# A change to a kernel

A Trainium2 kernel in raw Bass. Each change is traced through the code before it is run; then its result is given, and at the end why.

## The inputs

From the reference program:

~~~python
D_MODEL = 1024
BATCH = 1
SEQ = 256
DEPTH = 2
CTX_LEN = 256
GRID_W = 64
CHUNK = 64
CONV_W = 5
EPS = 1e-6
SSD_HEAD_DIM = 64
SSD_INNER = D_MODEL
SSD_HEADS = SSD_INNER // SSD_HEAD_DIM
SSD_GROUPS = 2
SSD_STATE = 128
SSD_CONV_DIM = SSD_INNER + 2 * SSD_GROUPS * SSD_STATE
GLA_HEADS = 4
GLA_KEY = D_MODEL // 2
GLA_VAL = D_MODEL
GLA_DK = GLA_KEY // GLA_HEADS
GLA_DV = GLA_VAL // GLA_HEADS
GLA_GATE_RANK = 16
GLA_GATE_NORM = 16.0
GDN_DK = 128
GDN_DV = 128
GDN_QK_HEADS = D_MODEL // GDN_DK
GDN_V_HEADS = 2 * GDN_QK_HEADS
GDN_KEY = GDN_QK_HEADS * GDN_DK
GDN_VAL = GDN_V_HEADS * GDN_DV
GDN_CONV_DIM = 2 * GDN_KEY + GDN_VAL
D_FF = ((8 * D_MODEL + 3 * 256 - 1) // (3 * 256)) * 256
EV_SPLITS = (SSD_INNER, SSD_CONV_DIM, SSD_HEADS, SSD_HEADS,
             GLA_KEY, GLA_KEY, GLA_VAL, GLA_VAL, GLA_GATE_RANK, GLA_GATE_RANK)
EV_IN = sum(EV_SPLITS)
EV_OUT = SSD_INNER + GLA_VAL
OD_IN = sum(OD_SPLITS)
OD_OUT = GDN_VAL
~~~

The reference program's inputs, by name, type and shape:

~~~text
x: float32 [1, 256, 1024]
c: float32 [1, 1024]
ctx: float32 [1, 256, 1024]
c_ctx: float32 [1024]
mod_w: float32 [2, 1024, 6144]
mod_b: float32 [2, 6144]
norm_mix: float32 [2, 1024]
norm_ffn: float32 [2, 1024]
ffn_w1: float32 [2, 1024, 2816]
ffn_w3: float32 [2, 1024, 2816]
ffn_w2: float32 [2, 2816, 1024]
ev_w_in: float32 [1, 1024, 5696]
ssd_conv_w: float32 [1, 5, 1536]
ssd_conv_b: float32 [1, 1536]
ssd_dt_bias: float32 [1, 2, 16]
ssd_a_log: float32 [1, 2, 16]
ssd_d: float32 [1, 16]
ssd_norm: float32 [1, 1024]
gla_gate_w: float32 [1, 2, 16, 512]
gla_gate_b: float32 [1, 2, 512]
gla_norm: float32 [1, 256]
ev_w_out: float32 [1, 2048, 1024]
od_w_in: float32 [1, 1024, 6208]
gdn_conv_w: float32 [1, 5, 4096]
gdn_dt_bias: float32 [1, 2, 16]
gdn_a_log: float32 [1, 2, 16]
gdn_norm: float32 [1, 128]
od_w_out: float32 [1, 2048, 1024]
final_norm: float32 [1024]
~~~

## The kernel

This version passes the check below. Parts that the changes do not touch are left out, as marked.

~~~python
from contextlib import ExitStack
import numpy as np
import concourse.bass as bass
from concourse import mybir
P = 128
F32 = mybir.dt.float32
ALU = mybir.AluOpType
ACT = mybir.ActivationFunctionType
AX_X = mybir.AxisListType.X
D = 1024
KC = D // P
CTX = 256
LAT = 256
T = CTX + LAT
# ... lines 15 to 32 left out
GDN_DK = 128
GDN_DV = 128
V_H = 16
CB = 256
RING = 3
LEV = 7
XBC_T = (D + 2 * SSD_G * P) // P
EV = {"z": 0, "xbc": 1024, "dt": 2560, "q": 2592, "k": 3104, "v": 3616, "r": 4640, "gl": 5664}
OD = {"q": 0, "k": 1024, "v": 2048, "z": 4096, "ab": 6144}
DIRS = (0, 1)
# ... lines 43 to 54 left out
NROW = 144
# ... lines 56 to 94 left out
def gdn_masks():
# ... lines 96 to 102 left out
    for ty in range(2):
        for h in range(2):
            d = h ^ ty
            rows = slice(64 * h, 64 * h + 64)
            out[rows, ty, rows] = beyond[d]
            out[rows, 2 + ty, rows] = incl[d]
            out[rows, 4 + ty, rows] = inner[d]
            out[rows, 6, 64 * ty:64 * ty + 64] = incl[d]
            out[rows, 7, 64 * ty:64 * ty + 64] = span[d]
    return out
MOD_FIRST = 4
# ... lines 114 to 120 stand in the diff
class Plan:
    def __init__(self):
# ... lines 123 to 181 left out
def pack_weights(w):
    slots = []
    def put(mat, r0, kc, c0, cols):
        a = np.zeros((P, KC * CB), mat.dtype)
        part = mat[r0:r0 + kc * P, c0:c0 + cols].reshape(kc, P, cols).transpose(1, 0, 2)
        a[:, :kc * cols] = part.reshape(P, kc * cols)
        slots.append(a)
    def wide(mat, c0, n, kcs=(KC,)):
# ... lines 190 to 251 left out
def backbone(nc, x_in, w_in, cols_in, rows_in, gate_in, const_in, out):
    plan = make_plan()
    ctx = ExitStack()
    with ctx:
        def sb(name, shape):
            name += "_sb"
            return ctx.enter_context(nc.sbuf_tensor(name, shape, F32))
        def sem(name):
            return ctx.enter_context(nc.semaphore(name))
        xT = sb("xT", [P, KC, T])
# ... lines 262 to 265 left out
        rows = sb("rows", [1, NROW])
        mod = sb("mod", [P, 2, 48, 2])
        gain = sb("gain", [P, 2, 2, KC, 2])
        wide = sb("wide", [P, 3, T])
        small = sb("small", [P, 1024])
        gl_tmp = sb("gl_tmp", [P, T])
# ... lines 272 to 276 left out
        extra = sb("extra", [P, 3072])
        psum = ctx.enter_context(nc.psum_tensor("psum", [P, 8, 512], F32))
# ... lines 279 to 282 left out
        def cl(name, i=0, n=1):
            return cols[:, COLS[name][0] + i:COLS[name][0] + i + n]
# ... lines 285 to 293 left out
        ident, ones, le, ge, gt, lt = (cm(n) for n in ("ident", "ones", "le", "ge", "gt", "lt"))
# ... lines 295 to 299 left out
        stat = small[:, 224:256]
# ... lines 301 to 352 left out
        z1 = area(arena, 16384, 2, 2 * D)
        o1 = hT[:, :, :].rearrange("p a b -> p (a b)").rearrange("p (a b) -> p a b", a=2)
        mixT1 = area(arena, 0, 16, LAT)
        das = area(small, 256, 8, V_H)
# ... lines 357 to 364 left out
        g_vn = area(ws, 8704, 4, P)
        gdn_mask = const[:, CI["msk0"]:CI["msk0"] + GDN_MASKS, :]
        spare = const[:, CI["msk0"] + GDN_MASKS:CI["pick"], :].rearrange("p a b -> p (a b)")
        g_vs = area(spare, 0, 4, P)
# ... lines 369 to 411 left out
        def level_bank(u):
# ... lines 413 to 418 stand in the diff
            return (item_banks(n)[1], n % 4 // 2 * 256) if n < 8 else (item_banks(n)[1], 0)
# ... lines 420 to 426 stand in the diff
            if i < 8:
# ... lines 428 to 445 left out
        def chunk(c):
            s, cc = c // 4, c % 4
            ty, ab = cc // 2, (0, 1, 1, 0)[cc]
# ... lines 449 to 456 left out
        def paired(a, j):
            at = j // 2 * CTX
            if j % 2:
                return a[:, at + 64:at + 192]
            return a[:, at:at + CTX].rearrange("p (a b) -> p a b", b=64)[:, 0:4:3, :]
        def att_unit(b, m):
            if b == 2:
                return xT[:, m // 4, m % 4 * 64:m % 4 * 64 + 64]
            return att_ctx[:, m, :]
# ... lines 466 to 479 left out
        s_out = sem("stored")
# ... lines 481 to 483 left out
        S = {n: sem(n) for n in """
# ... lines 485 to 491 stand in the diff
        conv_sems = {stage: {n: sem(f"{n}_{stage}") for n in "conv padded silu tr tr_taken".split()}
                     for stage in ("xbc", "qkv")}
        s_masks = sem("gdn_masks_loaded")
        s_x = sem("stream_loaded")
        s_levels = sem("level_masks_loaded")
        G = {n: sem(f"gdn_{n}") for n in """
            dec seg exp kk mul mask r_init laned eliminated r_out z z_copied off inv diag
            ks r v_added x vs_taken vn_taken sd s s_scaled q q_scaled q_taken o o_taken
            """.split()}
        block = ctx.enter_context(nc.Block())
        def drained(eng, b):
# ... lines 503 to 505 left out
            def own(ins, s):
                counts[id(s)] = counts.get(id(s), 0) + 1
                eng.wait_ge(s, counts[id(s)])
            def link(ins):
                own(ins.then_inc(steps, 1), steps)
# ... lines 511 to 514 left out
                 "qkv": dict(tiles=32, n_tr=32, q_tiles=8, w="conv_w1")}
# ... lines 516 to 525 left out
        def seg(s):
# ... lines 527 to 531 left out
        MIX_AT = {"ssd": (0, 0, 1), "gla": (8, 8, 2), "gdn": (16, 12, 1)}
        NORMS = {"mix0": (0, 0, 0), "ffn0": (0, 1, 0), "mix1": (1, 0, 0), "ffn1": (1, 1, 1), "fin": (None, None, 1)}
        @block.sync
        def _(sp):
# ... lines 536 to 541 left out
            for n, (ncol, kc, release) in enumerate(plan.blocks):
# ... lines 543 to 549 left out
                if n == out1:
                    sp.wait_ge(s_done, out_of("z1", 7) + 1)
                    for m in range(len(MOD1_SLOTS)):
                        if m >= 2 and m % 2 == 0:
                            sp.wait_ge(S["mod1_used"], m // 2)
                        elif m >= 2:
                            sp.wait_ge(S["mod_rows"], MOD1_EARLY + m // 2)
                        sp.dma_start(mod1_home[:, m % 2, :], w_in[len(plan.blocks) + m, :, :]).then_inc(s_mod1[m % 2], 16)
                    sp.wait_ge(G["inv"], 4)
                if n < FIRST:
                    sp.dma_start(first_home[:, n, :], w_in[n, :, :]).then_inc(s_first[n], 16)
                    continue
                if n >= FIRST + RING:
                    kind, value = plan.blocks[n - RING][2]
                    if kind == "rows" and value > LATE:
                        sp.wait_ge(S["mod_rows"], value - LATE)
                    else:
                        sp.wait_ge({"done": s_done, "used": s_used, "rows": S["late_rows"], "z": S["z_done"]}[kind], value)
                sp.dma_start(ring[:, (n - FIRST) % RING, 0:kc * ncol], w_in[n, :, 0:kc * ncol]).then_inc(s_w[(n - FIRST) % RING], 16)
            sp.wait_ge(S["final_ready"], KC)
            sp.dma_start(out.rearrange("p (a b) -> p a b", b=LAT), xT[:, :, CTX:T]).then_inc(s_out, 16)
            sp.wait_ge(s_out, 16)
        @block.tensor
        def _(pe):
            def mm(o, l, r, start=True, stop=True):
                return nc.tensor.matmul(o, l, r, start=start, stop=stop)
            def slot(n, ncol, kc):
# ... lines 577 to 689 left out
            def modulation0():
# ... lines 691 to 717 left out
                columns(MOD_FIRST - 1).then_inc(S["mod_columns"], 1)
                keep_clock(2)
            def mod1_rows(q):
                if q > 0:
                    pe.wait_ge(S["mod_taken"], q)
                mod_products(plan.stages["mod1"][q][0], 7).then_inc(S["mod_rows"], 1)
            def mod1_half(m):
                q, half = MOD1_EARLY + m // 2, m % 2
                if m == 0:
                    pe.wait_ge(G["inv"], 1)
                if half == 0:
                    pe.wait_ge(S["mod_copied"], q)
                pe.wait_ge(s_mod1[m % 2], 16 * (m // 2 + 1))
                w = mod1_home[:, m % 2, :].rearrange("p (c n) -> p c n", c=KC // 2)
                for c in range(KC // 2):
                    last = mm(psum[32 * c:32 * c + 2, BQ, :], csilu[:, half * KC // 2 + c, :], w[:, c, :],
                              start=(half == 0), stop=(half == 1))
                last.then_inc(S["mod_rows"] if half else S["mod1_used"], 1)
            def mod1_columns(q):
                pe.wait_ge(S["mod_copied"], q + 1)
                if q > MOD1_EARLY:
                    pe.wait_ge(S["mod_taken"], q)
                for t in range(4):
                    last = mm(psum[:, 7, 2 * t:2 * t + 2], mod_piece[:, t * P:(t + 1) * P], cm("pick")[:, 0:2])
                last.then_inc(S["mod_columns"], 1)
# ... lines 743 to 918 left out
            def transpose_mix(tag, src, n_tiles, toks, first=0):
                for t in range(first, n_tiles):
                    pe.wait_ge(S["merged"], MIX_AT[tag][1] + t // MIX_AT[tag][2] + 1)
                    if MIX_AT[tag][0] + t - 1 > 0:
# ... lines 923 to 931 stand in the diff
                    pe.wait_ge(S["gk"], j)
# ... lines 933 to 1039 left out
            def key_rows(h):
                if h < 2:
                    pe.wait_ge(G["mul"], 8)
# ... lines 1043 to 1047 left out
            def ffn(i):
                lo = i * CTX
                gemm_after(f"ff{i}", lambda c: hT[:, c, lo:T], lo, f"ffn{i}")
                for j in range(1, 2 * D_FF // CB):
                    gemm(f"ff{i}", j, lambda c: hT[:, c, lo:T], KC, lo=lo)
                pe.wait_ge(S["hidden"], (i + 1) * FC)
                gemm_and_norm(f"dn{i}", lambda c: hidden[:, c, lo:T], FC, ("mix1", "fin")[i])
            def gdn():
                def item(b, nl):
                    s, ty, e0 = batch(b)
                    n, t = item_no(b, nl), nl % 4
                    j = 2 * s + t // 2
                    PA = item_banks(n)[0]
                    dec = wide[:, n % 2, :].rearrange("p (u y) -> p u y", y=64)
                    if n == 0:
                        pe.wait_ge(S["l2_ln"], 16)
                        pe.wait_ge(S["l2_mul"], 8)
                        pe.wait_ge(conv_sems["qkv"]["tr_taken"], 16)
                    elif n == 20:
                        pe.wait_ge(G["inv"], 3)
                    if n > 8:
                        pe.wait_ge(G["exp"], n)
                    elif 2 <= n < 8:
                        pe.wait_ge(G["exp"], n - 1)
                    pe.wait_ge(G["dec"], n + 1)
# ... lines 1073 to 1080 left out
                    last.then_inc(G["seg"], 1)
# ... lines 1082 to 1084 left out
                    if n > 8:
                        pe.wait_ge(G["mul"], n)
                    elif n >= 2:
                        pe.wait_ge(G["mul"], n - 1)
                    for q in range(4):
# ... lines 1090 to 1097 left out
                        else:
                            for h in range(2):
                                at = blk(j, h)
                                last = mm(psum[halves(h), PB, 64 * q:64 * q + 64], k1[:, hq, at:at + 64], q1[:, hq, at - CTX:at - CTX + 64])
                    last.then_inc(G["kk"], 1)
                def off_diagonal_first(b, halves_of=(0, 1)):
                    pe.wait_ge(G["r_out"], b + 1)
                    if b >= 2:
                        pe.wait_ge(G["mul"], item_no(b, 7) + 1)
                    for hf in halves_of:
                        for u in range(16):
                            m = 16 * hf + u
                            for p in (0, 64):
                                last = mm(psum[p + 32:p + 64, half_bank(b, hf), 32 * u:32 * u + 32],
                                          u_part(b)[p:p + 32, m // 8, 1, m % 8], turned(b, m)[p:p + 32])
                        last.then_inc(G["z"], 1)
                def off_diagonal_second(b, halves_of=(0, 1)):
                    s, ty, e0 = batch(b)
                    base_r = bases(b)[0]
                    for hf in halves_of:
                        pe.wait_ge(G["z_copied"], 2 * b + hf + 1)
                        for u in range(16):
                            m = 16 * hf + u
                            for h in range(2):
                                rows = slice(64 * h + 32, 64 * h + 64)
                                zu, ru = z_home(b, hf)[rows, 32 * u:32 * u + 32], base_r[rows, m]
                                cols_ = slice(32 * u, 32 * u + 32)
# ... lines 1125 to 1128 left out
                        last.then_inc(G["off"], 1)
                def solve(i):
                    c, g = i // 4, i % 4
                    ty, ab, j, e = chunk(c)
                    if g == 0 and c % 2 == 0:
                        pe.wait_ge(G["inv"], c // 2 + 1)
# ... lines 1135 to 1142 left out
                    for v in range(4):
                        for h in range(2):
                            rows = halves(h)
# ... lines 1146 to 1153 left out
                def reads(i):
                    c, g = i // 4, i % 4
                    ty, ab, j, e = chunk(c)
# ... lines 1157 to 1166 left out
                def query_reads(i):
                    c, g = i // 4, i % 4
                    ty, ab, j, e = chunk(c)
# ... lines 1170 to 1182 left out
                def state_steps(i):
                    c, g = i // 4, i % 4
                    ty, ab, j, e = chunk(c)
# ... lines 1186 to 1188 left out
                    for q in range(2):
                        for h in range(2):
                            last = mm(psum[:, BS[h ^ ty], 256 * q:256 * q + 256],
                                      k_tok1[halves(h), j, (2 * g + q) * P:(2 * g + q + 1) * P],
                                      g_vs[halves(h), 2 * q:2 * q + 2, :].rearrange("p a b -> p (a b)"))
                    last.then_inc(G["sd"], 1)
                def outputs(i):
                    c, g = i // 4, i % 4
# ... lines 1197 to 1210 stand in the diff
                for g in range(1, 8):
                    gemm_tok("z1", g, (2, 3))
# ... lines 1213 to 1215 left out
                    elif g < 6:
                        key_rows(2 * g - 4)
                        key_rows(2 * g - 3)
                    elif g == 6:
# ... lines 1220 to 1222 left out
                for g in range(4, 8):
                    drained(pe, out_of("z1", g))
# ... lines 1225 to 1232 stand in the diff
                        reads(i + 1)
                    elif SUMMED < i < 30:
# ... lines 1235 to 1280 left out
            pe.wait_ge(S["mixed"], 8)
# ... lines 1282 to 1286 left out
            def gla_transposes():
                transpose_mix("gla", o0, 8, TT)
                pe.wait_ge(S["mixed"], 16)
# ... lines 1290 to 1292 left out
            small1_and_first_queries()
# ... lines 1294 to 1303 stand in the diff
        def _(act):
            link, own = in_order(act, steps["act"])
            def f(o, i, func, **kw):
                return nc.scalar.activation(o, i, func, **kw)
            def load_tables(n):
                nc.scalar.add_instruction(mybir.InstLoadActFuncSet(name=nc.get_next_instruction_name(), ins=[], outs=[], act_func_set_id=n))
            def mod_copy(q):
                b = out_of("mod0", q)
                act.wait_ge(s_done, b + 1)
                f(mod_row[:, q * 512:(q + 1) * 512], psum[:, b % 4, :], ACT.Copy).then_inc(s_drained[b % 4], 1)
                act.wait_ge(s_drained[b % 4], b // 4 + 1)
            def late_copy(q):
# ... lines 1316 to 1318 left out
                own(f(late_row, psum[:, 4, :], ACT.Copy).then_inc(S["late_copied"], 1), S["late_copied"])
# ... lines 1320 to 1436 left out
            def mixed(tag, n_tiles, at, scale, dest, width):
                for t in range(n_tiles):
                    act.wait_ge(S["mix_transposed"], MIX_AT[tag][0] + t + 1)
                    own(f(dest[:, at + t, :], psum[:, 6 + t % 2, 0:width], ACT.Copy, scale=scale(t)).then_inc(S["mixed"], 1), S["mixed"])
# ... lines 1441 to 1559 left out
            def gdn():
                def item(b, nl):
                    n, t = item_no(b, nl), nl % 4
                    PA = item_banks(n)[0]
                    act.wait_ge(G["seg"], n + 1)
                    if nl < 4:
                        ins = f(u_flat(b)[:, 512 * t:512 * t + 512], psum[:, PA, :], ACT.Exp)
                    elif b == 2:
                        ins = f(xT[:, 2 * t:2 * t + 2, 0:CTX], psum[:, PA, :].rearrange("p (a b) -> p a b", b=CTX), ACT.Exp)
                    else:
                        ins = f(att_ctx[:, 8 * t:8 * t + 8, :], psum[:, PA, :].rearrange("p (a b) -> p a b", b=64), ACT.Exp)
                    own(ins.then_inc(G["exp"], 1), G["exp"])
                def z_copies(b):
                    for hf in range(2):
                        act.wait_ge(G["z"], 2 * b + hf + 1)
                        own(f(z_home(b, hf), psum[:, half_bank(b, hf), :], ACT.Copy).then_inc(G["z_copied"], 1), G["z_copied"])
                def inverse(b, h):
                    s, ty, e0 = batch(b)
                    y = g_inv[ty]
                    src = bases(b)[h ^ ty]
                    for i in range(2):
                        rows = slice(64 * h + 32 * i, 64 * h + 32 * i + 32)
                        to = y[rows, :, 32 * i:32 * i + 32]
# ... lines 1583 to 1585 left out
                    if h == 1:
                        own(ins.then_inc(G["diag"], 1), G["diag"])
                def inverse_off(b):
                    s, ty, e0 = batch(b)
                    y = g_inv[ty]
                    for hf in range(2):
                        act.wait_ge(G["off"], 2 * b + hf + 1)
                        for h in range(2):
                            d = h ^ ty
                            rows = slice(64 * h + 32 * d, 64 * h + 32 * d + 32)
# ... lines 1596 to 1598 left out
                    own(ins.then_inc(G["inv"], 1), G["inv"])
                def key_rows(h):
                    act.wait_ge(S["k_tr1"], h + 1)
                    own(f(k_tok1[:, :, h * P:(h + 1) * P], psum[:, 6 + h % 2, :].rearrange("p (a b) -> p a b", a=TT),
                          ACT.Copy).then_inc(S["k_tok1"], 1), S["k_tok1"])
                def gate(g):
                    b = out_of("z1", g)
                    act.wait_ge(s_done, b + 1)
                    f(z1[:, :, g * CB:(g + 1) * CB], psum[:, b % 4, :].rearrange("p (a b) -> p a b", a=2), ACT.Silu).then_inc(s_drained[b % 4], 1)
                    act.wait_ge(s_drained[b % 4], b // 4 + 1)
                def take(i):
                    c, g = i // 4, i % 4
                    ty, ab, j, e = chunk(c)
                    act.wait_ge(G["x"], i + 1)
                    if c < 7:
                        for v in range(4):
# ... lines 1615 to 1623 stand in the diff
                        for v in range(4):
                            at = (4 * g + v) * P
                            ins = f(o1[:, ab, at:at + P], psum[:, BQ, v * P:(v + 1) * P], ACT.Copy, scale=eg[:, e, 4 * g + v:4 * g + v + 1])
                        own(ins.then_inc(G["q_scaled"], 1), G["q_scaled"])
                def read_scaled(i):
                    c, g = i // 4, i % 4
                    ty, ab, j, e = chunk(c)
# ... lines 1631 to 1635 left out
                def scale_state(i):
                    c, g = i // 4, i % 4
                    ty, ab, j, e = chunk(c)
# ... lines 1639 to 1645 left out
                def squares(c, g):
                    act.wait_ge(G["o_taken"], 4 * (c - 4) + g + 1)
                    ab = chunk(c)[1]
# ... lines 1649 to 1651 left out
                def head_scales(first, end):
                    link(f(stat[:, first:end], stat[:, first:end], ACT.Ln, scale=1.0 / GDN_DV, bias=eps_col[:, 0:1]))
                    own(f(stat[:, first:end], stat[:, first:end], ACT.Exp, scale=-0.5).then_inc(S["mix_rs"], 1), S["mix_rs"])
# ... lines 1655 to 1676 left out
                for i in range(32):
# ... lines 1678 to 1686 left out
                    if i == 1:
                        act.wait_ge(S["inv_zeroed"], 2)
                        act.wait_ge(G["r_out"], 2)
# ... lines 1690 to 1695 stand in the diff
                        inverse(OFF_FIRST[i], 0)
                    if i in OFF_SECOND:
                        inverse(OFF_SECOND[i], 1)
                    if i in OFF_TAKEN:
                        inverse_off(OFF_TAKEN[i])
                    if i in MOD1_COPIED:
# ... lines 1702 to 1710 stand in the diff
            act.wait_ge(S["eps_set"], 1)
            own(f(csilu, cl("c", 0, 16).rearrange("p (a b) -> p a b", b=2), ACT.Silu).then_inc(S["c_ready"], 1), S["c_ready"])
            load_tables(LOG_EXP)
            act.wait_ge(S["rows_copied"], 1)
# ... lines 1715 to 1718 left out
            for i in range(2):
# ... lines 1720 to 1723 left out
                f(dtT[:, half], psum[32:64, b % 4, 0:CTX], ACT.Copy).then_inc(s_drained[b % 4], 1)
                act.wait_ge(s_drained[b % 4], b // 4 + 1)
            own(f(stat[:, 0:1], stat[:, 0:1], ACT.Copy).then_inc(S["gl_ready"], 1), S["gl_ready"])
            own(f(stat[:, 1:2], stat[:, 1:2], ACT.Copy).then_inc(S["dt_copied"], 1), S["dt_copied"])
# ... lines 1728 to 1735 left out
            ffn(0)
            norm("mix1")
# ... lines 1738 to 1744 stand in the diff
        @block.vector
        def _(dve):
            link, own = in_order(dve, steps["dve"])
            V = nc.vector
            def tt(o, a, b, op):
                return V.tensor_tensor(o, a, b, op)
            def stt(o, a, sc, b, op0, op1):
                return V.scalar_tensor_tensor(out=o, in0=a, scalar=sc, in1=b, op0=op0, op1=op1)
# ... lines 1753 to 1756 left out
            def bc(a, axis, n):
                sh = list(a.shape)
                sh.insert(axis, n)
                return a.unsqueeze(axis).to_broadcast(sh)
# ... lines 1761 to 2037 left out
            def gdn():
# ... lines 2039 to 2051 left out
                def to_lanes(b):
                    s, ty, e0 = batch(b)
# ... lines 2054 to 2060 left out
                    dve.wait_ge(G["r_init"], b + 1)
                def eliminate(b, ks):
                    lane_m, lane_r = lanes(b)
                    for k in ks:
# ... lines 2065 to 2067 left out
                        link(tt(lane_r[:, 0:k, k:32], lane_r[:, 0:k, k:32], tmp, ALU.subtract))
                def from_lanes(b):
                    lane_r = lanes(b)[1]
                    base_r, base_t = bases(b)
                    if b == 1:
                        dve.wait_ge(G["eliminated"], 1)
                    elif b == 3:
                        dve.wait_ge(G["inv"], 3)
                    if b == 1:
                        V.transpose(base_t.rearrange("p a u r -> p r a u"), lane_r)
                    else:
                        V.transpose(base_t.rearrange("p m r -> p r m"), lane_r)
                    own(V.transpose(base_r.rearrange("p m c -> p c m"), lane_r.rearrange("p r c -> p c r")).then_inc(G["r_out"], 1), G["r_out"])
                def update(i):
                    c, g = i // 4, i % 4
                    ty, ab, j, e = chunk(c)
                    dve.wait_ge(G["sd"], i + 1)
                    if c > 0:
                        for v in range(4 * g, 4 * g + 4):
                            st = g_state[:, 1, v]
                            stt(st, st, g_last[:, 1 ^ ty, e, v:v + 1], psum[:, BS[1], v % 4 * P:(v % 4 + 1) * P], ALU.mult, ALU.add)
# ... lines 2089 to 2096 left out
                def add_values(i):
                    c, g = i // 4, i % 4
                    ty, ab, j, e = chunk(c)
                    dve.wait_ge(G["ks"], i - 3)
                    dve.wait_ge(G["x"], i - 1)
                    for v in range(4):
                        at = (4 * g + v) * P
# ... lines 2104 to 2116 stand in the diff
                    dve.wait_ge(G["q"], i - 15)
                    for v in range(4):
                        at = (4 * g + v) * P
                        o = o1[:, ab, at:at + P]
                        ins = stt(o, psum[:, BQ, v * P:(v + 1) * P], eg[:, e, 4 * g + v:4 * g + v + 1], o, ALU.mult, ALU.add)
                    own(ins.then_inc(G["q_taken"], 1), G["q_taken"])
                def collect(i):
                    c, g = i // 4, i % 4
                    ty, ab, j, e = chunk(c)
                    if c < 6:
# ... lines 2127 to 2133 stand in the diff
                eliminate(0, range(31, 24, -1))
                for nl in range(4):
# ... lines 2136 to 2141 left out
                own(V.memset(g_inv[0].rearrange("p a b -> p (a b)"), 0.0).then_inc(S["inv_zeroed"], 1), S["inv_zeroed"])
                from_lanes(1)
                for i in range(32):
# ... lines 2145 to 2158 left out
                        update(i)
                    if i in MOD1_TAKEN:
# ... lines 2161 to 2171 stand in the diff
            link(V.memset(stat, 1.0))
            dve.wait_ge(S["rows_spread"], 1)
            own(copy(row_bc, psum[:, 7, 0:NROW]).then_inc(S["rows_copied"], 1), S["rows_copied"])
            modulation0()
            link(V.memset(glT[2 * RANK:2 * RANK + 1, :], 1.0))
# ... lines 2177 to 2180 left out
            own(tt(dt, psum[:, 7, 0:128].rearrange("p (a b) -> p a b", a=TT), bc(row_bc[:, 0:32], 1, TT), ALU.add).then_inc(S["dt_raw"], 1), S["dt_raw"])
            dve.wait_ge(S["dt_ln"], 1)
            link(stt(dt, dt, 0.0, tmp128, ALU.max, ALU.add))
            own(stt(da, dt, -1.0, bc(a_exp[:, 0:32], 1, TT), ALU.mult, ALU.mult).then_inc(S["decay"], 1), S["decay"])
# ... lines 2185 to 2193 left out
            for ty in range(2):
                for h in range(2):
                    d, rows = h ^ ty, halves(h)
# ... lines 2197 to 2204 left out
            for ty in range(2):
                for h in range(2):
                    d, rows = h ^ ty, halves(h)
# ... lines 2208 to 2219 left out
        def _(pool):
            link, own = in_order(pool, steps["pool"])
            G_ = nc.gpsimd
            def tt(o, a, b):
                return G_.tensor_tensor(o, a, b, ALU.mult)
            def bc(a, axis, n):
                sh = list(a.shape)
                sh.insert(axis, n)
                return a.unsqueeze(axis).to_broadcast(sh)
            pool.wait_ge(S["decay"], 1)
            pool.wait_ge(conv_sems["xbc"]["tr_taken"], 10)
            for u in range(32):
# ... lines 2232 to 2235 left out
                own(tt(g_decay[:, d], bc(da[:, w // 4, at:at + 4], 2, P), bc(upto_incl[d], 1, 4)).then_inc(S["ssd_r"], 1), S["ssd_r"])
            def gdn():
                def lanes_init(b):
                    s, ty, e0 = batch(b)
                    if b > 1:
                        pool.wait_ge(G["r_out"], b)
                    if b == 2:
                        pool.wait_ge(s_done, out_of("z1", 7) + 1)
                    link(G_.memset(lane_r_flat(b), 0.0))
                    own(G_.tensor_copy(lane_r_flat(b)[:, 0:1024:33], b_lane[:, 2 * ty + s]).then_inc(G["r_init"], 1), G["r_init"])
                def item(b, nl):
                    s, ty, e0 = batch(b)
                    n, t = item_no(b, nl), nl % 4
                    if n in (8, 20):
                        pool.wait_ge(G["off"], 2 if n == 8 else 6)
                    if n >= 2:
                        pool.wait_ge(G["seg"], n - 1)
                    v = 8 * (t % 2)
                    own(tt(wide[:, n % 2, :].rearrange("p (u y) -> p u y", y=64), bc(das[:, e0 + t // 2, v:v + 8], 2, 64),
                           bc((g_span if nl < 4 else g_upto)[ty], 1, 8)).then_inc(G["dec"], 1), G["dec"])
                def eliminate(b):
                    lane_m, lane_r = lanes(b)
                    for k in range(31, 0, -1):
                        w = 32 - k
                        tmp = pool_tmp[:, 0:k * w].rearrange("p (r c) -> p r c", c=w)
                        link(tt(tmp, bc(lane_m[:, k, 0:k], 2, w), bc(lane_r[:, k, k:32], 1, k)))
                        ins = G_.tensor_tensor(lane_r[:, 0:k, k:32], lane_r[:, 0:k, k:32], tmp, ALU.subtract)
                        if k > 1:
                            link(ins)
                        else:
                            own(ins.then_inc(G["eliminated"], 1), G["eliminated"])
                def mask(b, nl):
                    s, ty, e0 = batch(b)
                    n, t = item_no(b, nl), nl % 4
                    pool.wait_ge(G["mul"], n + 1)
                    for i in range(2):
                        a = att_half(b, t, i).rearrange("p (u c) -> p u c", c=64)
                        ins = tt(a, a, bc(g_upto[ty], 1, 4))
                    own(ins.then_inc(G["mask"], 1), G["mask"])
                pool.wait_ge(S["l2_sum"], 16)
                item(0, 0)
                item(0, 1)
                lanes_init(0)
                item(0, 2)
                item(0, 3)
                for nl in range(4):
                    item(1, nl)
                lanes_init(1)
                pool.wait_ge(G["laned"], 1)
                eliminate(1)
                for i in range(32):
                    if slot_item(i):
                        item(*slot_item(i))
                    if i == 0:
                        pool.wait_ge(G["inv"], 1)
                        G_.memset(g_inv[1].rearrange("p a b -> p (a b)"), 0.0).then_inc(S["inv_zeroed"], 1)
                        pool.wait_ge(S["inv_zeroed"], 2)
                        lanes_init(2)
                    if i in TO_LANES and i > 4:
# ... lines 2295 to 2300 stand in the diff
            pool.wait_ge(conv_sems["qkv"]["tr_taken"], 16)
            gdn()
def kernel(**inputs):
    import concourse.bacc as bacc
    from concourse.bass_utils import run_bass_kernel_spmd
    w = {n: np.asarray(a) for n, a in inputs.items()}
    xT = np.concatenate([w["ctx"][0], w["x"][0]]).T.reshape(KC, P, T).transpose(1, 0, 2).reshape(P, -1)
    arrays = {"x": xT, "w": pack_weights(w), "cols": pack_columns(w), "rows": pack_rows(w),
# ... lines 2309 to 2317 left out
~~~

## The check

Each version is built for the chip and then run in the instruction-level simulator with its race detector on. The run must end, and the outputs must be finite and agree with the reference within bounds. A version can fail by a data race, a semaphore race, a deadlock, NaN or inf, wrong values, a read of memory that it has not written, or a refusal by the build. The simulator fills memory that was never written with NaN and refuses most reads of bytes that still belong to an earlier tile. The race detector takes semaphore waits and drains, with what follows from them, as order. Queue order serves between TensorE's matmuls and transposes, except in the row-tile case below; on another engine it does not order a compute instruction's write after an earlier compute instruction's read, whatever the distance. It also counts as data races, when nothing orders them, two engines on one PSUM bank and 32-partition quadrant, reads included; two matmuls from different row tiles of one tiling mode into one bank and quadrant; and two Pool instructions in which different Q7 cores both read or both write the same 16 partitions, the cores being counted from each operand's start partition. A wait on an engine's compute instruction covers its earlier compute instructions. Most reads of SBUF or PSUM bytes last written under another tensor's name are refused, padding included.

## Change 1, to the kernel above

~~~diff
--- before.py
+++ after.py
@@ -114,7 +114,7 @@
 LATE = 12 - MOD_FIRST
 FIRST = 2 * MOD_FIRST
 MOD1_EARLY = 4
-MOD1_SLOTS = (1, 2, 3, 4, 5, 6, 6, 7, 7, 8, 9, 10, 11, 12, 13, 14)
+MOD1_SLOTS = (4, 5, 6, 6, 7, 7, 8, 8, 9, 9, 10, 10, 11, 12, 13, 14)
 LATE_AT = {("xbc", 0): (0,), ("xbc", 1): (1,), ("xbc", 2): (2,), ("xbc", 3): (3,), ("xbc", 4): (4,), ("xbc", 5): (5,),
            ("small0", 0): (6,), ("qk0", 0): (7,), ("qk0", 1): (8,), ("qk0", 2): (9,), ("v0", 3): (10, 11),
            ("r0", 0): (12,), ("r0", 1): (13,), ("r0", 2): (14,), ("r0", 3): (15,)}
@@ -413,6 +413,10 @@
             return 4 + u % 3
         LEVEL_UNITS = 5
         BR, BQ, BX, BS, BO = 2, 3, 4, (5, 6), 7
+        def corrected(i):
+            return g_vs if i == 31 else g_vn
+        def out_bank(i):
+            return BS[0] if i == 31 else BO
         def item_banks(n):
             return ((4, 5), (6, 7))[n % 2] if n < 8 else (0, 1)
         def product_bank(n):
@@ -420,7 +424,7 @@
         def products_of(n):
             return min(n + 1, 4) if n < 8 else n - 3
         def half_bank(b, hf):
-            return ((4, 5), (7, 2), (0, 1), (0, 1))[b][hf]
+            return ((4, 5), (7, 3), (0, 1), (0, 1))[b][hf]
         def item_no(b, nl):
             return 4 * b + nl if nl < 4 else 12 + 4 * (b - 2) + nl
         def slot_item(i):
@@ -485,7 +489,7 @@
             ab_ln ab_raw beta c_ready decay dt_ln dt_raw edge edge_sums eps_set final_ready gk
             gk_ln gk_raw gl_ready gla_att gla_exp gla_far gla_kdec gla_lv gla_masked gla_near gla_out
             gla_qk gla_scores gla_taken gla_zeroed h_ready hidden k_copied k_tok k_tok1 k_tr k_tr1 l2_ln l2_mul l2_rs
-            l2_sq l2_sum merged mix_rs mix_transposed mixed banks_zeroed mod_columns mod_copied mod_rows mod_taken mod1_used rows_copied rows_spread rs scaled
+            l2_sq l2_sum merged gated_last mix_rs mix_transposed mixed banks_zeroed mod_columns mod_copied mod_rows mod_taken mod1_used rows_copied rows_spread rs scaled
             square square_used ssd_bc ssd_diag ssd_dt ssd_exp ssd_masked ssd_p ssd_pair ssd_r ssd_seg ssd_summed ssd_x ssd_y
             dt_copied dt_turned late_rows late_copied late_columns late_taken summed neg_eg beta_lanes inv_zeroed z_done z_taken z_ready
             """.split()}
@@ -923,9 +927,17 @@
                         pe.wait_ge(S["mixed"], MIX_AT[tag][0] + t - 1)
                     for j in range(toks):
                         o = psum[:, 6 + t % 2, j * P:(j + 1) * P]
-                        if tag == "gdn":
-                            o = paired(psum[:, 6 + t % 2, :], j)
                         last = nc.tensor.transpose(o, src[:, j, t * P:(t + 1) * P], ident)
+                    last.then_inc(S["mix_transposed"], 1)
+            def transpose_heads(pairs):
+                for p in pairs:
+                    pe.wait_ge(S["merged"], MIX_AT["gdn"][1] + 2 * p + 2)
+                    pe.wait_ge(S["gated_last"], p // 2 + 1)
+                    pe.wait_ge(S["mixed"], MIX_AT["gdn"][0] + p - 1)
+                    for h in (2 * p, 2 * p + 1):
+                        for j in range(2):
+                            o = paired(psum[:, 6 + p % 2, h % 2 * LAT:(h % 2 + 1) * LAT], j)
+                            last = nc.tensor.transpose(o, o1[:, j, h * P:(h + 1) * P], ident)
                     last.then_inc(S["mix_transposed"], 1)
             def gates(j):
                 if j > 0:
@@ -1197,14 +1209,16 @@
                     ty, ab, j, e = chunk(c)
                     pe.wait_ge(G["vn_taken"], i - 15)
                     pe.wait_ge(G["mask"], 4 if c < 6 else 8)
-                    if i > 16:
+                    if i == 31:
+                        pe.wait_ge(G["s"], 28)
+                    elif i > 16:
                         pe.wait_ge(G["o_taken"], i - 16)
                     else:
                         pe.wait_ge(S["mod_taken"], 12)
                     for v in range(4):
                         for h in range(2):
                             rows = halves(h)
-                            last = mm(psum[rows, BO, v * P:(v + 1) * P], att_unit(c // 2, 16 * ab + 4 * g + v)[rows], g_vn[rows, v, :])
+                            last = mm(psum[rows, out_bank(i), v * P:(v + 1) * P], att_unit(c // 2, 16 * ab + 4 * g + v)[rows], corrected(i)[rows, v, :])
                     last.then_inc(G["o"], 1)
                 for nl in range(4):
                     item(0, nl)
@@ -1225,8 +1239,6 @@
                 off_diagonal_first(1)
                 for i in range(32):
                     solve(i)
-                    if i == 3:
-                        pe.wait_ge(G["inv"], 2)
                     if i > 16:
                         outputs(i - 1)
                     if 3 <= i <= SUMMED:
@@ -1294,10 +1306,10 @@
             conv_stage("qkv")
             gdn()
             def gdn_transposes():
-                transpose_mix("gdn", o1, 16, 2, 10)
-                pe.wait_ge(S["mixed"], 32)
-            transpose_mix("gdn", o1, 10, 2)
-            pe.wait_ge(S["mixed"], 24)
+                transpose_heads(range(5, 8))
+                pe.wait_ge(S["mixed"], 24)
+            transpose_heads(range(5))
+            pe.wait_ge(S["mixed"], 20)
             gemm_and_norm("out1", lambda c: mixT1[:, c, :], 16, "ffn1", gdn_transposes)
             ffn(1)
         @block.scalar
@@ -1615,9 +1627,11 @@
                             ins = f(g_vs[:, v], psum[:, BX, v * P:(v + 1) * P], ACT.Copy, scale=te[:, e, 4 * g + v:4 * g + v + 1])
                         own(ins.then_inc(G["vs_taken"], 1), G["vs_taken"])
                     if c >= 4:
-                        if i > 16:
+                        if i == 31:
+                            act.wait_ge(G["sd"], 28)
+                        elif i > 16:
                             act.wait_ge(G["o"], i - 16)
-                        ins = f(g_vn.rearrange("p a b -> p (a b)"), psum[:, BX, :], ACT.Copy)
+                        ins = f(corrected(i).rearrange("p a b -> p (a b)"), psum[:, BX, :], ACT.Copy)
                         own(ins.then_inc(G["vn_taken"], 1), G["vn_taken"])
                     if 4 <= c < 6:
                         act.wait_ge(G["q"], i - 15)
@@ -1690,6 +1704,7 @@
                         inverse(1, 0)
                     if i == 2:
                         inverse(1, 1)
+                    if i == 3:
                         inverse_off(1)
                     if i in OFF_FIRST:
                         z_copies(OFF_FIRST[i])
@@ -1702,9 +1717,11 @@
                         mod1_copy(MOD1_COPIED[i], BQ)
                     if i >= 25:
                         squares(6 + (i - 25) // 4, (i - 25) % 4)
-                    if i == 29:
+                    if i == 28:
                         head_scales(16, 32)
-                head_scales(0, 12)
+                    if i == 30:
+                        head_scales(0, 8)
+                head_scales(8, 12)
                 squares(7, 3)
                 head_scales(12, 16)
             act.wait_ge(s_in, 64)
@@ -1738,7 +1755,10 @@
             gdn_inputs()
             conv_stage("qkv")
             gdn()
-            mixed("gdn", 16, 0, lambda t: cl("gdn_norm"), mixT1, LAT)
+            for p in range(8):
+                act.wait_ge(S["mix_transposed"], MIX_AT["gdn"][0] + p + 1)
+                own(f(mixT1[:, 2 * p:2 * p + 2, :].rearrange("p a b -> p (a b)"), psum[:, 6 + p % 2, :], ACT.Copy,
+                      scale=cl("gdn_norm")).then_inc(S["mixed"], 1), S["mixed"])
             norm("ffn1")
             ffn(1)
             norm("fin")
@@ -2104,13 +2124,12 @@
                         ins = stt(g_r[i % 2][:, v], psum[:, BR, v * P:(v + 1) * P], neg_eg[:, e, 4 * g + v:4 * g + v + 1],
                                   v1[:, j, at:at + P], ALU.mult, ALU.add)
                     own(ins.then_inc(G["v_added"], 1), G["v_added"])
-                def merge(i, heads):
-                    dve.wait_ge(S["mix_rs"], 3 if i == 1 else 4 if heads[0] < 12 else 5)
+                def merge(heads):
+                    dve.wait_ge(S["mix_rs"], 4 if heads[0] < 8 else 5 if heads[0] < 12 else 6)
                     for h in heads:
-                        o = o1[:, i, h * P:(h + 1) * P]
-                        ins = stt(o, o, stat[:, i * 16 + h:i * 16 + h + 1], z1[:, i, h * P:(h + 1) * P], ALU.mult, ALU.mult)
-                        if i == 0:
-                            own(ins.then_inc(S["merged"], 1), S["merged"])
+                        o = o1[:, 0, h * P:(h + 1) * P]
+                        ins = stt(o, o, stat[:, h:h + 1], z1[:, 0, h * P:(h + 1) * P], ALU.mult, ALU.mult)
+                        own(ins.then_inc(S["merged"], 1), S["merged"])
                 def collect_reads(i):
                     c, g = i // 4, i % 4
                     ty, ab, j, e = chunk(c)
@@ -2127,7 +2146,7 @@
                         dve.wait_ge(G["q_scaled"], i - 15)
                     dve.wait_ge(G["o"], i - 15)
                     o = o1[:, ab, 4 * g * P:4 * (g + 1) * P]
-                    own(tt(o, o, psum[:, BO, :], ALU.add).then_inc(G["o_taken"], 1), G["o_taken"])
+                    own(tt(o, o, psum[:, out_bank(i), :], ALU.add).then_inc(G["o_taken"], 1), G["o_taken"])
                 for nl in range(4):
                     item(0, nl)
                 to_lanes(0)
@@ -2161,11 +2180,10 @@
                         mod1_taken(MOD1_TAKEN[i])
                     if i == 16:
                         ffn_gain(1)
-                    if i >= 30:
-                        merge(1, range(8 * (i - 30), 8 * (i - 29)))
                 collect(31)
-                merge(0, range(12))
-                merge(0, range(12, 16))
+                merge(range(8))
+                merge(range(8, 12))
+                merge(range(12, 16))
             own(V.memset(psum[:, 0:5, :], 0.0).then_inc(S["banks_zeroed"], 1), S["banks_zeroed"])
             link(V.memset(eps_col[:, 0:1], EPS))
             own(V.memset(eps_col[:, 1:2], float(np.log(GDN_DK ** -0.5))).then_inc(S["eps_set"], 1), S["eps_set"])
@@ -2295,6 +2313,12 @@
                         lanes_init(TO_LANES[i])
                     if slot_item(i) and slot_item(i)[1] >= 4:
                         mask(*slot_item(i))
+                pool.wait_ge(S["mix_rs"], 3)
+                for g in range(4):
+                    o = o1[:, 1, 4 * g * P:4 * (g + 1) * P]
+                    link(tt(o, o, z1[:, 1, 4 * g * P:4 * (g + 1) * P]))
+                    o = o.rearrange("p (a b) -> p a b", b=P)
+                    own(tt(o, o, bc(stat[:, 16 + 4 * g:20 + 4 * g], 2, P)).then_inc(S["gated_last"], 1), S["gated_last"])
             pool.wait_ge(S["beta_lanes"], 1)
             pool.wait_ge(s_masks, 16)
             pool.wait_ge(S["edge"], 2)
~~~

### Trace

1. Hunks in order.
 - `MOD1_SLOTS` starts at slot 4 instead of 1 and ends at 14 as before.
 - `corrected(i)`/`out_bank(i)`: item 31 uses `g_vs` and bank 5 in place of `g_vn` and bank 7.
 - `half_bank(1, 1)` goes from bank 2 to bank 3 (`BQ`).
 - New semaphore `gated_last`.
 - `transpose_heads(pairs)` puts two heads in banks 6/7 per step.
 - `outputs(31)` waits `G["s"]` 28.
 - PE loses its `G["inv"]` 2 wait at i == 3.
 - `mixed` limits become 20 and 24.
 - `take(31)` waits `G["sd"]` 28 and writes `corrected(31)`.
 - `inverse_off(1)` moves to ACT trip 3.
 - Head scales are split (16–32 at 28, 0–8 at 30, 8–12, 12–16).
 - ACT copies pairs into `mixT1`.
 - DVE merges token block 0 only; Pool gates block 1.

2. Slots. The list has 16 entries, m = 0..15 at 4,5,6,6,7,7,8,8,9,9,10,10,11,12,13,14. Second halves (odd m) fall at 5,6,7,8,9,10,12,14, all distinct, so a dictionary keyed by slot keeps all eight. The tables `MOD1_COPIED` and `MOD1_TAKEN` are left out; whether they derive from the list is not visible.
 Trip by hand: m = 2 at slot 6 waits `mod_copied` 5, the copy of q = 4, whose rows end at m = 1, slot 5. m = 4 at 7 waits `mod_copied` 6, after m = 3 at slot 6. The loads follow: m = 4 waits `mod1_used` 2, which comes from m = 2; m = 5 waits `mod_rows` 6, which comes from m = 3. No cycle if copies follow the slots. The last is still slot 14, so `mod_taken` 12 before `outputs(16)` keeps its place.

3. Bank 3 for batch 1, entry. Does `off_diagonal_first(1)` meet an undrained z1 product? `gemm_tok("z1", g, (2, 3))` uses one of banks 0 to 3 per group, and `for g in range(4, 8): drained(pe, out_of("z1", g))` precedes it. All four banks are drained; closed.

4. Bank 3, exit. The removed PE wait held bank 2 until ACT had read it, since `reads(4)` at PE trip 3 writes `BR` = 2. Batch 1 no longer uses bank 2, so that purpose is gone. The first `g_inv[1]` use is c = 2, i = 8, where `solve` waits `G["inv"]` c//2+1 = 2. That closes the solve side.

5. Does `mod1_half(0)` in PE trip 4 write bank 3 before ACT's `inverse_off(1)` has read it? Its printed waits are `G["inv"]` 1, `mod_copied` 4 and the load: none reaches inverse 2. The order must come from the rest of trip 4. `BX` is one bank, so each solve needs the previous take; taking `take(i)` to be in the left-out lines at the head of the ACT trip, `take(3)` precedes `inverse_off(1)`, so that wait does not cover it. `state_steps(4)` reads `g_vs` of `take(4)`, which ACT issues after `inverse_off(1)`; a `vs_taken` 5 wait before it would cover the read. Whether `mod1_half` stands behind `state_steps(4)` is in lines left out. The start at 4, just past ACT trip 3, fits that arrangement. Open, no failure shown.

6. Rows left in bank 3. `mod1_half` writes rows 32c and 32c+1 only, and other rows keep finite values. Bank 3 already carried z1 products before. If the copy takes the whole bank, `pick` is what drops them; finite leftovers do not make NaN. Bank 7 columns come after `mod_copied` q+1 with q at least 4, and ACT's copy lies behind `inverse_off(1)` in its queue. Closed.

7. Item 31, `g_vs`. ACT last writes `g_vs` in takes with c < 7, i = 27. `state_steps(27)` reads it, and its `sd` is 28. `take(31)` waits `sd` 28, then copies BX flat [P, 512] into four by 128. The bytes lie in `const` under the same name as before. PE waits `vn_taken` 31 − 15 = 16, and takes 16..31 give exactly 16. Closed.

8. Item 31, bank 5. The state products i = 0..27 write banks 5 and 6; DVE's update reads them. `outputs(31)` waits `G["s"]` 28. The increment is in lines left out; one per update over i < 28 gives 28. `collect(31)` waits `G["o"]` 16 and reads bank 5 as its single PSUM input. Later transposes use banks 6 and 7, so none touches bank 5. Bank 7 for pair 1 waits a `merged` count raised after `collect(30)` and `collect(31)` in DVE's order.

9. Head scales. Squares run at i = 25..28 for c = 6 (ab = 1) and 29..31 plus the tail for c = 7 (ab = 0). At 28, `squares(6, 3)` precedes `head_scales(16, 32)`; at 30, `squares(7, 1)` precedes `head_scales(0, 8)`; `squares(7, 2)` at 31 precedes (8, 12). The old waits 3, 4, 5 imply two earlier increments, so the new counts are 3, 4, 5, 6, matching `merge` and Pool's 3. Does a scale directly after its squares lack a wait? The old tail also went from `squares(7, 3)` straight to `head_scales(12, 16)`, but the lines that link squares are left out. ACT's wait `o_taken` 12 for `squares(6, 3)` was there at 28 already, so no new cycle arises.

10. Pool gating. `mix_rs` 3 follows ACT's squares of block 1, which follow `o_taken` 12, DVE's `collect(27)`. Chunk 7 is ab = 0, so nothing else writes `o1[:, 1]`. Shapes: [P, 512] times `z1[:, 1]`, then [P, 4, 128] times `stat` broadcast [P, 4, 128]; all SBUF, which the Trainium skill requires of GpSimd. `link` waits before the second product, and each core stays on its own 16 partitions. DVE merges touch only `o1[:, 0]`, and ACT writes other `stat` columns. Closed.

11. Merges. Heads 0–7 wait 4, 8–11 wait 5, 12–15 wait 6, each after ACT has squared those heads. `merged` rises 12 to 28 with one `own` each. Removing `merge(1, …)` loses no increment, since only block 0 incremented.

12. Transposes. Pair p waits `merged` 12 + 2p + 2: 14 for p = 0, 28 for p = 7. `gated_last` p//2 + 1 covers heads 4g..4g+3: pairs 6 and 7 wait 4. `mixed` 16 + p − 1 covers pair p − 2's copy of the same bank (p = 2 waits 17, pair 0 done); p = 0 waits 15 for the earlier bank 6 tile, p = 1 waits 16.
 `paired` on a 256-column slice gives columns 64:192 for j = 1 and blocks 0 and 3 for j = 0: all 256 filled per head. The pair fills 512 columns, one bank. ACT copies 512 into `mixT1[:, 2p:2p+2]`, contiguous, with the same [P, 1] scale. `mixed` 20 means four pairs, eight chunks; 24 means all sixteen. The old 24 and 32 meant the same chunks.

13. Forecast. The late-stage changes balance in count, bytes and order. The riskiest new access is `mod1_half(0)` in bank 3 against `inverse_off(1)`; the cover is a `take(4)` wait in PE trip 4 ahead of it, in unprinted lines. A data race there is the likeliest failure, a stall from fixed copy slots next. No printed line shows a fault, so a pass is the better forecast.

Verdict before the run: it passes the check (chance of passing: 68 in 100).

### Result

The version failed with a data race.

~~~text
PsumBankConflict: PSUM bank conflict (core 0): PE WRITE(psum) and the earlier Activation READ(psum) both use PSUM bank 3, partitions 32-63, and nothing orders them: the earlier instruction is Activation instruction #642 and engine PE is only synchronized with Activation instructions through #639.
Prior Instruction I-9459 : ACT Activation wait:S[gdn_off]>=4 out=[dt.float32@ws_sb_set+302080:[[9216, 32], [64, 16], [1, 32]]] in=[dt.float32@psum_set+132608:[[4096, 32], [1, 512]], 0, -1, 0] func=ActivationFunctionType.Copy 
Current Instruction I-5268 :  PE Matmult out=[dt.float32@psum_set+132608:[[4096, 2], [1, 512]]] in=[dt.float32@hT_sb_set+512:[[4096, 128], [1, 512]], dt.float32@small_sb_set+146:[[1024, 128], [1, 2]]] start_tensor_calc=True stop_tensor_calc=False tile_size=(128, 32) tile_position=(0, 32) 
~~~

## Trying a fix

Step 5 found this race but left it open: PE's `mod1_half(0)` writes bank 3, partitions 32-63, while Activation #642 in `inverse_off(1)` (`gdn_off` >= 4) reads it. PE knows Activation only through #639. The write itself needs `G["inv"]` 2, so the fix belongs there.

~~~diff
--- before.py
+++ after.py
@@ -729,5 +729,5 @@
                 q, half = MOD1_EARLY + m // 2, m % 2
                 if m == 0:
-                    pe.wait_ge(G["inv"], 1)
+                    pe.wait_ge(G["inv"], 2)
                 if half == 0:
                     pe.wait_ge(S["mod_copied"], q)
~~~

`G["inv"]` 2 is raised by the last instruction of `inverse_off(1)`, so its reads of banks 7 and 3 precede the first modulation product; later halves follow in PE's queue. ACT raises it in trip 3, and PE asks for it around trip 4, so a cycle is unlikely, since batch 1's off-diagonal products likely stand earlier. The main risk is a second fault in the late gating or in the copy slots, which this race hid. Chance of passing: 86 in 100.

The patched version passed the check.

The run confirms that waiting for `G["inv"]` 2 in `mod1_half` clears the race and brings no deadlock; the patched version was not run on a chip. The patch cures the fault and keeps the move to bank 3 and the later `inverse_off(1)`. It holds the first modulation product, and PE's work queued behind it, until `inverse_off(1)` has read its banks. The forecast guessed where batch 1's off-diagonal products stand. Hunks that no run tested alone are not proven.

## Why change 1 failed

The deciding rule is in the message and on the Trainium skill's PSUM page: accesses by two engines to one bank and quadrant must be ordered. In the original kernel batch 1's second half lay in bank 2, apart from `BQ`, so `mod1_half` needed no order against its reads and a wait for 1 was enough. PE's wait for `G["inv"]` 2 in trip 3 played no part in that: the original slots start at 1, before it. The change put the half in `BQ`, deleted that wait and left the 1 in `mod1_half`.

By that page an overlap raises `PSUM_COLLISION` and corrupts reads, and an early matmul overwrites the data, so a chip is exposed to harm.

The trace in hindsight. Step 5 noted that none of `mod1_half`'s printed waits reaches inverse 2, then left the pair open on a supposed `take(4)` wait; step 13 turned that into "No printed line shows a fault". The printed lines did show the makings of one, unless a left-out line gave the order: a bank moved onto `BQ`, a wait of 1 where 2 was needed, and the only printed wait of 2 in that part of the loop deleted.

The lag was readable too. `if i > 16: outputs(i - 1)` has PE use item i − 1's take in trip i, which suggests `take(3)` in trip 4, ahead of `inverse_off(1)`. The message bears out that no wait covered the read.

Step 4 was right that the removed wait's bank 2 purpose was gone and that `solve` was covered; but neither it nor step 5 saw that the move to bank 3 gave that wait a new purpose. Step 5 also erred in taking the start at slot 4 as a sign of cover. Step 13's second risk, a stall from copy slots, did not show in the patched version.

To carry over. When a PSUM half moves to a bank that another engine also uses, or a wait is deleted, recheck what orders each pair of accesses by two engines to one bank and quadrant, here the new writer against the last read of the moved half; an order that only an unseen wait could give is not a closure.
